# A change to a kernel

A Trainium2 kernel in raw Bass. Each change is traced through the code before it is run; then its result is given, and at the end why.

## The inputs

From the reference program:

~~~python
D_MODEL = 1024
BATCH = 1
SEQ = 1024
DEPTH = 1
HEAD_DIM = 64
BLK = 128
CONV_CH = D_MODEL // 4
CONV_K = 31
SWA_HEADS = 4
SWA_KV_HEADS = 2
SWA_WINDOW = 128
RET_HEADS = 4
RET_QK = 64
RET_V = 128
NSA_HEADS = 4
NSA_CMP_LEN = 32
NSA_CMP_STRIDE = 16
NSA_CMP_HIDDEN = 256
NSA_SLC_LEN = 64
NSA_TOPN = 8
NSA_WINDOW = 512
NSA_FORCE = 1e4
N_EXPERTS = 64
TOP_K = 6
N_GROUPS = 8
TOPK_GROUPS = 4
D_EXPERT = D_MODEL // 4
ROUTE_SCALE = 2.5
MOE_BLK = 128
N_BRANCH = 4
ALPHA = (2 * DEPTH) ** 0.25
BETA = (8 * DEPTH) ** -0.25
LN_EPS = 1e-5
NEG_INF = -1e30
IN_WIDTHS = (
    2 * CONV_CH,
    SWA_HEADS * HEAD_DIM, SWA_KV_HEADS * HEAD_DIM, SWA_KV_HEADS * HEAD_DIM,
    RET_HEADS * RET_QK, RET_HEADS * RET_QK, RET_HEADS * RET_V, RET_HEADS * RET_V,
    NSA_HEADS * HEAD_DIM,
    HEAD_DIM, HEAD_DIM, HEAD_DIM, HEAD_DIM, HEAD_DIM, HEAD_DIM,
    3 * NSA_HEADS,
    N_BRANCH * D_MODEL,
)
kernel_name = 'hybrid_conv_swa_retention_nsa_moe_deepnorm'
~~~

The reference program's inputs, by name, type and shape:

~~~text
x: float32 [1, 1024, 1024]
w_in: float32 [1, 1024, 7308]
conv_dw: float32 [1, 31, 256]
conv_db: float32 [1, 256]
conv_ln_g: float32 [1, 256]
conv_ln_b: float32 [1, 256]
swa_sink: float32 [1, 4]
ret_gn_g: float32 [1, 512]
ret_gn_b: float32 [1, 512]
nsa_pe_k: float32 [1, 32, 64]
nsa_w1_k: float32 [1, 2048, 256]
nsa_w2_k: float32 [1, 256, 64]
nsa_pe_v: float32 [1, 32, 64]
nsa_w1_v: float32 [1, 2048, 256]
nsa_w2_v: float32 [1, 256, 64]
p_conv: float32 [1, 256, 1024]
p_swa: float32 [1, 256, 1024]
p_ret: float32 [1, 512, 1024]
p_nsa: float32 [1, 256, 1024]
w_out: float32 [1, 1024, 1024]
ln1_g: float32 [1, 1024]
ln1_b: float32 [1, 1024]
router_w: float32 [1, 64, 1024]
router_b: float32 [1, 64]
moe_wg: float32 [1, 64, 1024, 256]
moe_wu: float32 [1, 64, 1024, 256]
moe_wd: float32 [1, 64, 256, 1024]
sh_wg: float32 [1, 1024, 256]
sh_wu: float32 [1, 1024, 256]
sh_wd: float32 [1, 256, 1024]
ln2_g: float32 [1, 1024]
ln2_b: float32 [1, 1024]
~~~

## The kernel

This version passes the check below. Parts that the changes do not touch are left out, as marked.

~~~python
from contextlib import ExitStack
# ... lines 2 to 8 stand in the diff
S = 1024
KD = D // P
NT = S // P
HALF = 512
CONV_K, CONV_C = 31, 2
DH = 64
NCMP, CMP_LEN, CMP_STRIDE, CMP_HID = 63, 32, 16, 256
NSLC, SLC = 16, 64
E, NG, TOPG, TOPK, FE = 64, 8, 4, 6, 256
# ... lines 18 to 20 left out
ROUTE = 2.5
# ... lines 22 to 25 left out
MAXB = 128
# ... lines 27 to 33 left out
def constants():
# ... lines 35 to 65 left out
    return {k: np.ascontiguousarray(v, dtype=np.float32) for k, v in out.items()}
def constants_moe():
    r = np.arange(P)[:, None]
    out = {}
# ... lines 70 to 80 stand in the diff
    return {k: np.ascontiguousarray(v, dtype=np.float32) for k, v in out.items()}
def packed(tables):
    at, offs = 0, {}
# ... lines 84 to 242 left out
def bcast(ap, axis, n):
    ap = ap.unsqueeze(axis)
    shape = list(ap.shape)
    shape[axis] = n
    return ap.broadcast_to(shape)
class Order:
    def __init__(self, eng, sem):
        self.eng, self.sem, self.n = eng, sem, 0
# ... lines 251 to 254 left out
def front(nc, d, c_ap, c_at, yt, gates, y_done, half_merged, wo_in, piece_in, sem, keep):
    with ExitStack() as ctx:
        work_at = (nc.sbuf_base + 31) // 32 * 32
        def sb(name, shape, dt=F32):
            return ctx.enter_context(nc.sbuf_tensor(name, shape, dt))
        cst = sb('a_const', [P, c_ap.shape[1]])
        def const(name):
            at, width = c_at[name]
            return cst[:, at:at + width]
# ... lines 264 to 289 left out
        bank = [ctx.enter_context(nc.psum_tensor(f'a_bank{i}', [P, HALF], F32)) for i in range(8)]
# ... lines 291 to 346 left out
        W = work_at
        work = [nc.alloc_sbuf_tensor_at(f'work{i}', [P, KD * S], F32, offset=W + 4 * KD * S * i)[:, :] for i in range(2)]
        merged, w_out = (w.rearrange('p (k s) -> p k s', k=KD) for w in work)
# ... lines 350 to 531 left out
        def _(pe):
            def quarter(q):
                c, h, part = q // 4, q // 2 % 2, q % 2
# ... lines 535 to 556 left out
            for item in SCHEDULE:
# ... lines 558 to 589 left out
                elif what == 'ret_a':
# ... lines 591 to 605 left out
                    for e in range(2):
                        rows = slice(64 * e, 64 * e + 64)
# ... lines 608 to 660 left out
                elif what == 'hidden':
# ... lines 662 to 664 left out
                    for l in range(item[1], item[1] + HID_STEP):
                        for kv in range(2):
                            rows = slice(64 * kv, 64 * kv + 64)
# ... lines 668 to 683 left out
                elif what == 'cmp_score':
# ... lines 685 to 688 left out
                    for h in range(4):
                        rows = slice(64 * (h % 2), 64 * (h % 2) + 64)
# ... lines 691 to 694 left out
                elif what == 'score':
# ... lines 696 to 706 left out
                    L = pr['nb'] * P
                    for at in range(0, L, HALF):
                        w = min(HALF, L - at)
                        for e in range(2):
                            rows = slice(64 * e, 64 * e + 64)
# ... lines 712 to 714 left out
                elif what == 'pv':
# ... lines 716 to 722 left out
                    first = blocks[0] == 0 and kind != 'sel'
# ... lines 724 to 756 left out
        def _(act):
# ... lines 758 to 786 left out
            for item in SCHEDULE:
# ... lines 788 to 868 left out
                elif what == 'exp':
                    u = item[1]
                    (pr, h), s = unit(u), u % SLOTS
                    L = pr['nb'] * P
# ... lines 873 to 915 left out
        def _(dve):
# ... lines 917 to 920 left out
            for item in SCHEDULE:
# ... lines 922 to 995 left out
                elif what == 'ret_b':
# ... lines 997 to 1003 left out
                    else:
                        for e in range(2):
                            rows = slice(64 * e, 64 * e + 64)
# ... lines 1007 to 1046 left out
                elif what == 'max':
                    u = item[1]
                    (pr, h), s = unit(u), u % SLOTS
                    kind, n, L = pr['kind'], pr['n'], pr['nb'] * P
                    if u == 0:
                        order.after(dve.tensor_scalar(sink8[:, :], sink8[:, :], 8.0, None, ALU.mult))
                    table = {'swa': const('dist_swa'), 'win': const('dist_win'), 'sel': dist_n[:, 0:L]}[kind]
                    table = table[:, table.shape[1] - L:]
# ... lines 1055 to 1070 left out
                elif what == 'norm':
                    u = item[1]
                    (pr, h), s = unit(u), u % SLOTS
                    kind, n, L = pr['kind'], pr['n'], pr['nb'] * P
# ... lines 1075 to 1088 left out
                elif what == 'fill' and item[2] == 'pe':
                    dve.wait_ge(fill_out, item[1] + 1)
                    src = kcvc.rearrange('p (i l) -> p l i', l=CMP_STRIDE)
                    for part in range(2):
                        rows = slice(CMP_STRIDE * part, CMP_STRIDE * (part + 1))
# ... lines 1094 to 1144 left out
            for j in range(KD):
                for h in range(2):
# ... lines 1147 to 1157 left out
                                order.after(ins)
                    ins.then_inc(half_merged, 1)
        return work
# ... lines 1161 to 1167 stand in the diff
        x1_n = x1[:, 0:NT * D].rearrange('p (n d) -> p n d', d=D)
        x1_t = x1[:, NT * D + NU * D:2 * NT * D].rearrange('p (t k c) -> p t k c', t=NU, c=P)
        spare = x1[:, 2 * NT * D:2 * NT * D + 2048]
        scores = sb('scores', [P, NT, E])
# ... lines 1172 to 1177 left out
        bank = [ctx.enter_context(nc.psum_tensor(f'e_bank{i}', [P, HALF], F32)) for i in range(8)]
        s_gu = sh[:, 0:4096].rearrange('p (k f) -> p k f', k=KD)
        s_d = sh[:, 4096:6144].rearrange('p (k n) -> p k n', k=2)
        def const(name):
            at, width = c_at[name]
            return cst[:, at:at + width]
# ... lines 1184 to 1187 left out
        hidden, silu, u_sb = (norm1[:, 512 * i:512 * (i + 1)].rearrange('p (s f) -> p s f', s=2) for i in range(3))
        hid_t = [a.rearrange('p (j c) -> p j c', j=2) for a in (norm1[:, 1536:1792], work[:, 2048:2304])]
        n_blk, end_blk, le, ek = (norm1[:, 1792 + 64 * i:1792 + 64 * (i + 1)] for i in range(4))
# ... lines 1191 to 1204 left out
        u_hi = nc.alloc_sbuf_tensor_at('u_hi', [P, 2, 2, 2, FE], F32R, offset=work_at + 4 * 6 * D)
        x_hi = nc.alloc_sbuf_tensor_at('x_g_hi', [P, 2, KD, P], F32R, offset=work_at + 4 * 2 * D)
        x_lo = nc.alloc_sbuf_tensor_at('x_g_lo', [P, 4, P], F32R, offset=sh_at + 16 * D + 16 * P)
        u_lo = [nc.alloc_sbuf_tensor_at(f'u_lo{j}', [P, 2, 2, FE], F32R, offset=at) for j, at in enumerate(
# ... lines 1209 to 1230 stand in the diff
        e_in, s_gu_done = sem('early_in'), sem('s_gu_done')
        x_in = acc_row_in = piece_in
        ln_in, id_in = sem('ln_in'), sem('id_in')
# ... lines 1234 to 1238 left out
        d_hi_ready, d_lo_ready, h_hi_ready = sem('d_hi_ready'), sem('d_lo_ready'), sem('h_hi_ready')
        zero_set, zero_in = sem('zero_set'), sem('zero_in')
        scattered = [sem('scattered0'), sem('scattered1')]
# ... lines 1242 to 1250 stand in the diff
        x_scaled, acc_rest, last_done = sem('x_scaled'), sem('acc_rest'), sem('last_done')
# ... lines 1252 to 1264 stand in the diff
        def trips(eng):
            eng.wait_ge(tab_ready, 1)
            return eng.value_load(table[0:1, 2 * MAXB:2 * MAXB + 1], min_val=1, max_val=MAXB // 2 - 4)
# ... lines 1268 to 1274 stand in the diff
            return u.rearrange('p m k f -> p m (k f)')
        @block.sync
        def _(sp):
# ... lines 1278 to 1286 left out
            def up_landed(s, turn):
                sp.wait_ge(w_gu_in[s], 32 * turn + 32)
                sp.sem_inc(gu_landed, 1)
# ... lines 1290 to 1307 left out
            sp.dma_start(g1, d['ln1_g'].broadcast_to([P, D])).then_inc(ln_in, 16)
            sp.dma_start(b1, d['ln1_b'].broadcast_to([P, D])).then_inc(ln_in, 16)
            sp.dma_start(cst[:, :], consts_moe).then_inc(e_in, 16)
            sp.dma_start(rb[:, :], d['router_b'].broadcast_to([P, E])).then_inc(e_in, 16)
# ... lines 1312 to 1321 left out
            for t in range(NT):
                if t == NT - 1:
                    sp.wait_ge(mix_done, NT)
                    load_up(0, 0)
# ... lines 1326 to 1331 stand in the diff
            up_landed(0, 0)
            up_landed(1, 0)
# ... lines 1334 to 1347 left out
            for k in range(E - 4, E):
                step(k, k % 4, k // 4)
                if k == E - 3:
                    sp.wait_ge(gu_blocks, blocks_until(E - 4) + 2)
# ... lines 1352 to 1361 left out
            for t in range(NT):
                sp.dma_start(rows2[:, t, :], acc[t * P:(t + 1) * P, :]).then_inc(acc_row_in[t], 16)
            for t in range(NT - 1):
                sp.wait_ge(row_done, t + 1)
                sp.dma_start(out[0, t * P:(t + 1) * P, :], rows2[:, t, :]).then_inc(out_stored, 16)
            for h in range(2):
                cols = slice(h * HALF, (h + 1) * HALF)
                sp.wait_ge(last_done, h + 1)
                sp.dma_start(out[0, S - P:S, cols], rows2[:, NT - 1, cols]).then_inc(out_stored, 16)
            sp.wait_ge(out_stored, 16 * (NT + 1))
        @block.gpsimd
        def _(pool):
            def gather(s, blk):
                pool.wait_ge(idx_ready, blk + 1)
                if not isinstance(blk, int) or blk >= 2:
                    pool.wait_ge(xt_done, blk)
                pool.sem_inc(gathers, 1)
                pool.indirect_dma_start(out=x_g[:, s, :], out_offset=None, in_=x1d[:, :],
                                        in_offset=bass.IndirectOffsetOnAxis(ap=idx[:, s:s + 1], axis=0),
                                        bounds_check=S - 1, oob_is_err=False).then_inc(gathered[s], 16)
            def shared_hidden(t):
                s = t % 2
                pool.wait_ge(s_silu, t + 1)
                if t >= 2:
# ... lines 1386 to 1404 stand in the diff
                        gather(k, k)
                pool.wait_ge(s_y, t + 1)
                pool.tensor_tensor(s_acc[:, s, :], s_acc[:, s, :], s_row[:, s, :], ALU.add).then_inc(s_acc_ready, 1)
                pool.wait_ge(s_acc_ready, t + 1)
                pool.dma_start(acc[t * P:(t + 1) * P, :], s_acc[:, s, :]).then_inc(acc_in[s], 16)
# ... lines 1410 to 1414 left out
            def body(b, s, i, ahead=True):
# ... lines 1416 to 1418 left out
                pool.wait_ge(so_ready, b + 2)
                pool.wait_ge(scattered[s], 16 * i + 16)
                pool.sem_inc(gathers, 1)
                pool.indirect_dma_start(out=(acc, acc_odd)[s][:, :], out_offset=bass.IndirectOffsetOnAxis(ap=idx_out[:, s:s + 1], axis=0),
# ... lines 1423 to 1429 stand in the diff
            for s in range(2):
                body(2 * n + s, s, n, ahead=False)
# ... lines 1432 to 1436 left out
            for t in range(NT):
                pool.wait_ge(acc_row_in[t], 48)
                pool.dma_start(out=rows2[:, t, :], in_=acc_odd[t * P:(t + 1) * P, :], accum_op=ALU.add).then_inc(odd_in[t], 16)
            pool.wait_ge(ln_in2, 32)
            for t in range(NT - 1):
                pool.wait_ge(gained, t + 1)
                pool.tensor_tensor(rows2[:, t, :], rows2[:, t, :], b2, ALU.add).then_inc(row_done, 1)
        @block.tensor
        def _(pe):
# ... lines 1446 to 1455 left out
            def shared_up(t, part=None):
                s = t % 2
                if t >= 2 and part != 1:
                    pe.wait_ge(s_silu, t - 1)
                for k in range(KD) if part is None else range(4 * part, 4 * part + 4):
                    ins = pe.matmul(bank[s][:, :], turned_x1(t)[:, k, :], (s_gu if t < NU else tail_gu)[:, k, :], start=k == 0,
                                    stop=k == KD - 1)
                if part != 0:
                    ins.then_inc(s_gu_done, 1)
# ... lines 1465 to 1488 left out
            def up(blk, s, e, part):
                if part == 0:
                    pe.wait_ge(gu_landed, e + 1)
                    pe.wait_ge(xgt_ready, blk + 1)
                    pe.wait_ge(h_ready, blk + 1)
                split = part == 1 and not (isinstance(blk, int) and blk == 0)
                if split:
                    pe.wait_ge(u_lo_dve, 3 * blk)
                out = bank[s][:, :].rearrange('p (m f) -> p m f', m=2)
                for k in range(4 * part, 4 * part + 4):
                    if split:
                        j, i = divmod(k - 4, 2)
                        hi, lo = x_hi[:, s, k, :], x_lo[:, k - 4, :]
                        pe.matmul(out, hi, u_hi[:, j, :, i, :], start=False, stop=False)
                        pe.matmul(out, hi, u_lo[j][:, :, i, :], start=False, stop=False)
                        ins = pe.matmul(out, lo, u_hi[:, j, :, i, :], start=False, stop=k == KD - 1)
                    else:
                        ins = pe.matmul(out, x_gt[:, s, k, :],
                                        w_gu[:, bass.ds(e & 3, 1), :, k, :].rearrange('p a m f -> p (a m) f'),
                                        start=k == 0, stop=k == KD - 1)
                if part == 1:
                    ins.then_inc(gu_blocks, 1)
            def down(b, s):
                pe.wait_ge(d_lo_ready, 2 * b + 2)
                pe.wait_ge(ht_ready, b + 2)
                pe.wait_ge(y_act, b + 1)
                for h in range(2):
                    cols = slice(h * HALF, (h + 1) * HALF)
                    for j in range(2):
                        for i, (x, w) in enumerate(((h_hi, d_hi), (h_hi, d_lo), (h_lo, d_hi))):
# ... lines 1519 to 1543 stand in the diff
                if t:
                    pe.wait_ge(scored, t)
                for k in range(KD):
                    ins = pe.matmul(bank[6][:, t * E:(t + 1) * E], turned_x1(t)[:, k, :], r_t[:, k, :],
# ... lines 1548 to 1557 left out
            def blocks():
                pe.wait_ge(ek_done, 1)
                for i in range(2):
                    pe.matmul(bank[5][0:1, i * MAXB:(i + 1) * MAXB], ek[:, i:i + 1], ident, start=True, stop=True)
                pe.matmul(bank[5][0:1, 2 * MAXB:2 * MAXB + 1], ek[:, 2:3], const('ones')[:, 0:1], start=True,
                          stop=True).then_inc(tab_done, 1)
# ... lines 1564 to 1578 left out
            pe.wait_ge(half_merged, 2 * KD)
            pe.wait_ge(wo_in, 64)
# ... lines 1581 to 1593 left out
            pe.wait_ge(pre_read, NT - 1)
            shared_up(0)
# ... lines 1596 to 1608 stand in the diff
            blocks()
# ... lines 1610 to 1618 stand in the diff
            shared_down(2)
            shared_turn(3)
# ... lines 1621 to 1634 stand in the diff
                    ins = pe.transpose(bank[6][:, j * P:(j + 1) * P],
                                       hidden[:, s, :].rearrange('p (c k) -> p k c', k=2)[:, j, :], ident)
                ins.then_inc(ht_done, 1)
                if not ahead1:
                    pe.wait_ge(tail_in, 48)
# ... lines 1640 to 1648 stand in the diff
                down(b, s)
            turn(1, 1, 16)
            pe.wait_ge(words_ready, 1)
# ... lines 1652 to 1669 left out
        def _(act):
# ... lines 1671 to 1677 left out
            def up_high(slot, j):
                act.activation(up_part(u_hi[:, j, :, :, :]), up_weights(slot, j), ACT.Copy).then_inc(u_hi_ready, 1)
# ... lines 1680 to 1743 left out
            def tail_gated(t):
                act.wait_ge(s_gu_done, t + 1)
                act.activation(silu[:, t % 2, :], bank[t % 2][:, 0:FE], ACT.Silu).then_inc(s_silu, 1)
# ... lines 1747 to 1756 left out
            def body(b, s, i, ahead1=True, ahead=True):
                w = word_of(act, b)
                down_high(b, w & 63)
                act.wait_ge(ht_done, b + 3)
                act.activation(h_hi, bank[6][:, 0:2 * P].rearrange('p (j c) -> p j c', j=2), ACT.Copy
                               ).then_inc(h_hi_ready, 1)
                if ahead1:
                    gated(b + 1, 1 - s)
# ... lines 1765 to 1774 stand in the diff
                act.activation(y_out[:, s, HALF:D], bank[3][:, :], ACT.Copy).then_inc(y_act, 1)
            act.wait_ge(words_ready, 1)
# ... lines 1777 to 1782 left out
            def deviation(t):
                act.wait_ge(mv_done2, t + 1)
                act.activation(sd[:, t % 2:t % 2 + 1], mv[:, t % 2, 1:2], ACT.Sqrt, bias=eps[:, 0:1]).then_inc(sd_done2, 1)
# ... lines 1786 to 1812 left out
        def _(dve):
# ... lines 1814 to 1818 left out
            def normed1(t):
                s, row = t % 2, x1_n[:, t, :]
# ... lines 1821 to 1835 left out
                dve.tensor_tensor(row, row, b1, ALU.add).then_inc(x1_done, 1)
            def chosen(n):
# ... lines 1838 to 1852 left out
                X(dve.match_replace(cut, top, cand, -3e38))
                X(dve.tensor_scalar(mask[:, n, :], cut[:, 0:E], -3e38, None, ALU.is_equal))
                if n:
                    dve.tensor_tensor(run[:, n, :], run[:, n - 1, :], mask[:, n, :], ALU.add).then_inc(mask_done, 1)
# ... lines 1857 to 1888 stand in the diff
            X(dve.reduce_sum(n_blk[:, :], c8, AX.X))
            X(dve.memset(end_blk[:, :], 1.0))
            X(dve.tensor_tensor_scan(le[:, :], end_blk[:, :], n_blk[:, :], 0.0, ALU.mult, ALU.add))
            dve.tensor_copy(ends[:, :], le[0:1, :])
            X(dve.tensor_scalar(end_blk[:, :], le[:, :], const('row'), None, ALU.is_le))
            X(dve.reduce_sum(ek[:, 0:1], end_blk[:, :], AX.X))
            X(dve.tensor_tensor(end_blk[:, :], end_blk[:, :], n_blk[:, :], ALU.mult))
            X(dve.reduce_sum(ek[:, 1:2], end_blk[:, :], AX.X))
# ... lines 1897 to 1947 stand in the diff
                dve.tensor_tensor(up_part(u_lo[0]), up_weights(slot, 0), up_part(u_hi[:, 0, :, :, :]).bitcast(F32),
                                  ALU.subtract).then_inc(u_lo_dve, 1)
                dve.wait_ge(u_hi_ready, 2 * blk)
                dve.tensor_tensor(up_part(u_lo[1]), up_weights(slot, 1), up_part(u_hi[:, 1, :, :, :]).bitcast(F32),
                                  ALU.subtract).then_inc(u_lo_dve, 1)
            def row_low(blk, s):
                dve.wait_ge(xgt_ready, blk + 1)
                dve.tensor_tensor(x_lo[:, :, :], bank[5][:, :].rearrange('p (k c) -> p k c', k=4),
                                  x_hi[:, s, 4:8, :].bitcast(F32), ALU.subtract).then_inc(u_lo_dve, 1)
            def down_low(b, slot):
                for j in range(2):
                    dve.wait_ge(d_hi_ready, 2 * b + j + 1)
                    dve.tensor_tensor(d_lo[:, j, :], w_d[:, bass.ds(slot, 1), j, :].rearrange('p a f -> p (a f)'),
                                      d_hi[:, j, :].bitcast(F32), ALU.subtract).then_inc(d_lo_ready, 1)
                dve.wait_ge(h_hi_ready, b + 1)
                dve.tensor_tensor(h_lo, bank[6][:, 0:2 * P].rearrange('p (j c) -> p j c', j=2), h_hi.bitcast(F32),
# ... lines 1964 to 2001 stand in the diff
            def tail_hidden(t):
                dve.wait_ge(s_silu, t + 1)
                dve.tensor_tensor(hidden[:, t % 2, :], bank[t % 2][:, FE:2 * FE], silu[:, t % 2, :], ALU.mult
# ... lines 2005 to 2007 left out
            dve.wait_ge(ht_done, 2 * n + 3)
            tail_hidden(4)
            dve.wait_ge(ht_done, 2 * n + 4)
# ... lines 2011 to 2013 left out
            dve.wait_ge(ln_in2, 32)
            def scales(t):
                s = t % 2
                dve.wait_ge(sd_done2, t + 1)
# ... lines 2018 to 2023 left out
            for t in range(NT):
# ... lines 2025 to 2039 left out
                dve.bn_aggr(mv[:, s, :], stats[:, s, :, :]).then_inc(mv_done2, 1)
# ... lines 2041 to 2047 left out
            for h in range(2):
                cols = slice(h * HALF, (h + 1) * HALF)
                X(dve.tensor_tensor(rows2[:, NT - 1, cols], rows2[:, NT - 1, cols], g2[:, cols], ALU.mult))
                dve.tensor_tensor(rows2[:, NT - 1, cols], rows2[:, NT - 1, cols], b2[:, cols], ALU.add).then_inc(last_done, 1)
def program(nc, d, consts, c_at, consts_moe, e_at, out):
    yt = nc.dram_tensor('yt', (10, P, S), F32, kind='Internal').ap()
# ... lines 2054 to 2059 stand in the diff
        d = dict(d, ident=consts_moe[:, e_at['ident'][0]:e_at['ident'][0] + P])
        used = []
        def sem_mixers(name):
            used.append(nc.alloc_semaphore(name=name))
            return used[-1]
        y_done, half_merged, wo_in, piece_in = sem('y_done'), sem('half_merged'), sem('wo_in'), [sem(f'piece_in{i}') for i in range(8)]
        work = front(nc, d, consts, c_at, yt, gates, y_done, half_merged, wo_in, piece_in, sem_mixers, sem)
        for i in range(2):
            rings_at = (nc.sbuf_base + 31) // 32 * 32
            ctx.enter_context(nc.sbuf_tensor(f'held{i}', [P, KD * S], F32))
        merged, w_out = (w.rearrange('p (k s) -> p k s', k=KD) for w in work)
        assert nc.sbuf_base == rings_at + 4 * KD * S
# ... lines 2072 to 2078 stand in the diff
    nc = bacc.Bacc('TRN2', target_bir_lowering=False, num_devices=1)
    (c_tab, c_at), (e_tab, e_at) = packed(constants()), packed(constants_moe())
    arrays = {f'in_{k}': np.ascontiguousarray(inputs[k]) for k in IN_NAMES}
# ... lines 2082 to 2087 left out
~~~

## The check

Each version is built for the chip and then run in the instruction-level simulator with its race detector on. The run must end, and the outputs must be finite and agree with the reference within bounds. A version can fail by a data race, a semaphore race, a deadlock, NaN or inf, wrong values, a read of memory that it has not written, or a refusal by the build. The simulator fills memory that was never written with NaN and refuses most reads of bytes that still belong to an earlier tile. The race detector takes semaphore waits and drains, with what follows from them, as order. Queue order serves between TensorE's matmuls and transposes, except in the row-tile case below; on another engine it does not order a compute instruction's write after an earlier compute instruction's read, whatever the distance. It also counts as data races, when nothing orders them, two engines on one PSUM bank and 32-partition quadrant, reads included; two matmuls from different row tiles of one tiling mode into one bank and quadrant; and two Pool instructions in which different Q7 cores both read or both write the same 16 partitions, the cores being counted from each operand's start partition. A wait on an engine's compute instruction covers its earlier compute instructions. Most reads of SBUF or PSUM bytes last written under another tensor's name are refused, padding included.

## Change 1, to the kernel above

~~~diff
--- before.py
+++ after.py
@@ -2,7 +2,7 @@
 import numpy as np
 import concourse.bass as bass
 from concourse import mybir
-F32, F32R, I32, BF16 = mybir.dt.float32, mybir.dt.float32r, mybir.dt.int32, mybir.dt.bfloat16
+F32, F32R, I32 = mybir.dt.float32, mybir.dt.float32r, mybir.dt.int32
 ALU, ACT, AX = mybir.AluOpType, mybir.ActivationFunctionType, mybir.AxisListType
 P = 128
 D = 1024
@@ -70,11 +70,9 @@
     out['ident'] = np.eye(P)
     out['before'] = (r < np.arange(P)[None, :])
     out['ones'] = np.ones((P, P))
-    out['rank'] = np.tile(np.arange((NT + 1) * P)[None, :], (P, 1))
-    out['tile_tok'] = np.tile(P * np.arange(NT)[None, :] - 1024.0, (P, 1))
+    out['token'] = P * np.arange(NT)[None, :] + r
     out['row'] = r
-    out['neg_row'] = -1.0 * r
-    out['row_dummy'] = r + 1024.0
+    out['expert1'] = np.tile(np.arange(E)[None, :] + 1.0, (P, 1))
     out['even'] = (r % 2 == 0) & (r > 0)
     out['steps'] = np.tile(np.where(np.arange(8) > 0, P * np.arange(8), -1)[None, :], (P, 1))
     out['lower'] = np.tile((np.arange(8)[None, :] < np.arange(8)[:, None]).reshape(1, -1), (P, 1))
@@ -1161,7 +1159,7 @@
 CMP_FILL = next(item[1] for item in SCHEDULE if item[0] == 'fill' and item[2] == 'cmp')
 EARLY_LOADS = 16 * 5
 SPLIT = [(0, 2), (2, 4), (4, 8), (8, 10)]
-def back(nc, d, c_at, merged, w_out, work, rings_at, half_merged, wo_in, piece_in, consts_moe, x1d, acc, acc_odd, x1, out, sem):
+def back(nc, d, c_at, merged, w_out, work, rings_at, half_merged, wo_in, piece_in, consts_moe, x1d, acc, acc_odd, slots, x1, out, sem):
     with ExitStack() as ctx:
         def sb(name, shape, dt=F32):
             return ctx.enter_context(nc.sbuf_tensor(name, shape, dt))
@@ -1209,22 +1207,21 @@
             (sh_at + 20 * D, spare_at))]
         x_gt = work[:, 2048:4096].rearrange('p (s k c) -> p s k c', s=2, c=P)
         g2, b2 = (w_gu[:, 1, 1, 4 * i:4 * i + 4, :].rearrange('p k f -> p (k f)') for i in range(2))
-        zero_at = (nc.sbuf_base + 31) // 32 * 32
-        one_hot = sb('one_hot', [P, 2, NT, P], BF16)
-        assert nc.sbuf_base == zero_at + 4 * D
-        zero = nc.alloc_sbuf_tensor_at('zero', [P, D], F32, offset=zero_at)[:, :]
-        mask, run, pos = (spare[:, 512 * i:512 * (i + 1)].rearrange('p (n e) -> p n e', n=NT) for i in range(3))
+        zero = sb('zero', [P, D])[:, :]
+        slots_sb = sb('slots_sb', [P, (NT + 1) * E, 2], I32)
+        mask, run = (spare[:, 512 * i:512 * (i + 1)].rearrange('p (n e) -> p n e', n=NT) for i in range(2))
+        picked = spare[:, 1024:1024 + TOPK * E].rearrange('p (i e) -> p i e', i=TOPK)
         small = lambda at, width: spare[:, 1536 + at:1536 + at + width]
-        biased, t8, cand, cut, gate_w = small(0, E), small(64, E), small(128, E + 2), small(194, E + 2), small(260, E)
+        biased, t8, cand, cut, key = small(0, E), small(64, E), small(128, E + 2), small(194, E + 2), small(260, E)
         gs, cut_g, top_g, top, g_sum = small(324, 12), small(336, 12), small(348, 8), small(356, 8), small(364, 1)
+        key_top, gate6 = small(366, 8), small(374, TOPK)
         steps = work[:, 0:512].rearrange('p (e s) -> p e s', s=8)
-        info = sb('info', [P, NT, E, 6], BF16)
+        entry, place = sb('entry', [P, NT, TOPK, 2], I32), sb('place', [P, NT, TOPK], I32)
         table, ends = sb('table', [1, 2 * MAXB + 1], I32), sb('ends', [1, E], I32)
-        words = sb('words', [1, MAXB - 4], I32)
-        table_f, words_f = work[0:1, 3072:3072 + 2 * MAXB], work[0:1, 3072 + 2 * MAXB:3072 + 3 * MAXB - 4]
-        found, idx_f = sb('found', [P, 2, 6]), sb('idx_f', [P, 1])
-        row_gate = sb('row_gate', [P, 4])
-        idx_kept, idx, idx_out = sb('idx_kept', [P, 2], I32), sb('idx', [P, 2], I32), sb('idx_out', [P, 2], I32)
+        words = sb('words', [1, MAXB - 2], I32)
+        table_f = work[0:1, 3072:3072 + 2 * MAXB]
+        row_gate = sb('row_gate', [P, 2])
+        idx, idx_out = sb('idx', [P, 2], I32), sb('idx_out', [P, 2], I32)
         rows2 = x1[:, NT * D:2 * NT * D].rearrange('p (n d) -> p n d', d=D)
         tail_t = u_sb.rearrange('p s (j c) -> p s j c', j=2)
         scale, shift = sb('ln2_scale', [P, NT]), sb('ln2_shift', [P, NT])
@@ -1242,9 +1239,9 @@
         odd_in = [sem(f'odd_in{t}') for t in range(NT)]
         words_ready, u_hi_ready, u_lo_pool, u_lo_dve = (sem('words_ready'), sem('u_hi_ready'), sem('u_lo_pool'),
                                                         sem('u_lo_dve'))
-        d_order, mask_done, pos_done, ek_done, tab_done, tab_ready, route_ready = (
-            sem('d_order'), sem('mask_done'), sem('pos_done'), sem('ek_done'), sem('tab_done'), sem('tab_ready'),
-            sem('route_ready'))
+        d_order, mask_done, counted, ek_done, tab_done, tab_ready, placed, slots_put, slots_in, slots_set, key_read = (
+            sem('d_order'), sem('mask_done'), sem('counted'), sem('ek_done'), sem('tab_done'), sem('tab_ready'),
+            sem('placed'), sem('slots_put'), sem('slots_in'), sem('slots_set'), sem('key_read'))
         s_silu, s_h, s_ht, s_ht_out, s_down, s_y, s_acc_ready = (
             sem(n) for n in ('s_silu', 's_h', 's_ht', 's_ht_out', 's_down', 's_y', 's_acc_ready'))
         acc_in = [sem('acc_in0'), sem('acc_in1')]
@@ -1252,13 +1249,13 @@
         w_gu_in, w_d_in = ([sem(f'{n}{i}') for i in range(4)] for n in ('w_gu_in', 'w_d_in'))
         gathered = [sem('gathered0'), sem('gathered1')]
         gu_landed, d_landed, gu_blocks, d_blocks = sem('gu_landed'), sem('d_landed'), sem('gu_blocks'), sem('d_blocks')
-        oh_ready, idx_done, idx_ready, xt_done, xgt_ready, sg_ready, h_ready, ht_done, ht_ready, \
+        idx_ready, gate_ready, xt_done, xgt_ready, sg_ready, h_ready, ht_done, ht_ready, \
             y_act, gathers, so_ready = (
-                sem(n) for n in ('oh_ready', 'idx_done', 'idx_ready', 'xt_done', 'xgt_ready', 'sg_ready',
+                sem(n) for n in ('idx_ready', 'gate_ready', 'xt_done', 'xgt_ready', 'sg_ready',
                                  'h_ready', 'ht_done', 'ht_ready', 'y_act', 'gathers', 'so_ready'))
         scale_done, normed, gained = sem('scale_done'), sem('normed'), sem('gained')
-        ln_in2, mv_done2, sd_done2, row_done, out_stored, f_order = (
-            sem(n) for n in ('ln_in2', 'mv_done2', 'sd_done2', 'row_done', 'out_stored', 'f_order'))
+        ln_in2, mv_done2, sd_done2, row_done, out_stored = (
+            sem(n) for n in ('ln_in2', 'mv_done2', 'sd_done2', 'row_done', 'out_stored'))
         block = ctx.enter_context(nc.Block())
         CREDIT = ((gu_blocks, 2), (d_blocks, 2), (h_ready, 2), (ht_done, 2), (y_act, 1), (xt_done, 1),
                   (ht_ready, 1), (so_ready, 1))
@@ -1268,7 +1265,7 @@
         def expert_of(eng, b):
             return eng.value_load(table[0:1, bass.ds(b, 1)], min_val=0, max_val=E - 1)
         def word_of(eng, c):
-            return eng.value_load(words[0:1, bass.ds(c, 1)], min_val=0, max_val=9 * 2 ** 18 - 1)
+            return eng.value_load(words[0:1, bass.ds(c, 1)], min_val=0, max_val=2 ** 20 - 1)
         def up_weights(slot, j):
             return w_gu[:, bass.ds(slot, 1), :, 4 + 2 * j:6 + 2 * j, :].rearrange('p a m k f -> p (a m) (k f)')
         def up_part(u):
@@ -1326,6 +1323,9 @@
                 sp.wait_ge(x1_done, t + 1)
                 sp.dma_start(x1d[t * P:(t + 1) * P, :], x1_n[:, t, :]).then_inc(x1_stored, 16)
             load_up(1, 1)
+            sp.wait_ge(slots_put, 16 * NT * TOPK)
+            sp.dma_start(slots_sb[:, 0:NT * E, :].rearrange('p (j e) w -> p j (e w)', e=E),
+                         slots.rearrange('(j p e) w -> p j (e w)', j=NT, e=E)).then_inc(slots_in, 16)
             for t in range(NU, NT):
                 sp.wait_ge(x_scaled, t - NU + 1)
                 sp.dma_start(acc[t * P:(t + 1) * P, :], x1_n[:, t, :]).then_inc(acc_rest, 16)
@@ -1386,19 +1386,37 @@
                     pool.wait_ge(s_ht, t - 1)
                 pool.tensor_tensor(hidden[:, s, :], silu[:, s, :], u_sb[:, s, :], ALU.mult).then_inc(s_h, 1)
             pool.memset(zero, 0.0).then_inc(zero_set, 1)
+            pool.memset(slots_sb[:, :, 0], 4 * S)
+            pool.memset(slots_sb[:, :, 1], 0).then_inc(slots_set, 1)
             pool.wait_ge(zero_set, 1)
+            pool.wait_ge(slots_set, 1)
+            pool.dma_start(slots.rearrange('(p c) w -> p (c w)', p=P),
+                           slots_sb[:, 0:NT * E, :].rearrange('p c w -> p (c w)')).then_inc(zero_in, 16)
             pool.wait_ge(mix_done, 1)
             pool.dma_start(x1d[S:S + P, :], zero).then_inc(zero_in, 16)
             pool.dma_start(acc[S:S + P, :], zero).then_inc(scattered[0], 16)
             pool.dma_start(acc_odd[S:S + P, :], zero).then_inc(scattered[1], 16)
             for t in range(NT):
                 pool.dma_start(acc_odd[t * P:(t + 1) * P, :], zero).then_inc(zero_in, 16)
+            def place_rows(n):
+                pool.wait_ge(placed, n + 1)
+                for i in range(TOPK):
+                    pool.indirect_dma_start(out=slots[:, :],
+                                            out_offset=bass.IndirectOffsetOnAxis(ap=place[:, n, i:i + 1], axis=0),
+                                            in_=entry[:, n, i, :], in_offset=None, bounds_check=S * E - 1,
+                                            oob_is_err=False).then_inc(slots_put, 16)
+            pool.wait_ge(zero_in, 16 * NT + 32)
+            for n in range(NT - 2):
+                place_rows(n)
             pool.wait_ge(mix_done, NT)
             shared_hidden(0)
             for t in range(NU):
                 s = t % 2
                 if t + 1 < NU:
                     shared_hidden(t + 1)
+                if t == 0:
+                    place_rows(NT - 2)
+                    place_rows(NT - 1)
                 if t == 1:
                     pool.wait_ge(x1_stored, 16 * NT)
                     for k in range(2):
@@ -1423,7 +1441,6 @@
                                         in_=y_out[:, s, :], in_offset=None, bounds_check=S - 1, oob_is_err=False,
                                         compute_op=ALU.add
                                         ).then_inc(scattered[s], 16)
-            pool.wait_ge(zero_in, 16 * NT + 16)
             with pool.Fori(0, n) as i:
                 for s in range(2):
                     body(2 * i + s, s, i)
@@ -1519,25 +1536,17 @@
                             ins = pe.matmul(bank[2 + h][:, :], x[:, j, :], w[:, j, cols], start=j == 0 and i == 0,
                                             stop=j == 1 and i == 2)
                 ins.then_inc(d_blocks, 1)
-            def find(blk, s, e):
-                if isinstance(blk, int):
-                    pe.wait_ge(route_ready, 1)
-                pe.wait_ge(oh_ready, blk + 1)
-                if not isinstance(blk, int) or blk >= 1:
-                    pe.wait_ge(idx_ready, blk)
-                for t in range(NT):
-                    ins = pe.matmul(bank[7][:, 8 * s:8 * s + 6], one_hot[:, s, t, :],
-                                    info[:, t, bass.ds(e, 1), :].rearrange('p a b -> p (a b)'), start=t == 0, stop=t == NT - 1)
-                ins.then_inc(idx_done, 1)
             def counts(n):
                 pe.wait_ge(mask_done, n + 1)
+                if n:
+                    pe.wait_ge(key_read, n)
                 o = bank[7][:, n * E:(n + 1) * E]
                 ins = pe.matmul(o, const('before'), mask[:, n, :], start=True, stop=n == 0)
                 if n:
                     ins = pe.matmul(o, const('ones'), run[:, n - 1, :], start=False, stop=True)
                 if n == NT - 1:
                     ins = pe.matmul(bank[5][:, 0:E], const('ones'), run[:, n, :], start=True, stop=True)
-                    ins.then_inc(pos_done, 1)
+                ins.then_inc(counted, 1)
             def router(t):
                 pe.wait_ge(r_ready, 1)
                 pe.wait_ge(x1_t_out, t + 1)
@@ -1596,13 +1605,13 @@
             router(NT - 2)
             counts(NT - 4)
             turn_x1(NT - 1)
+            shared_up(1, 0)
             counts(NT - 3)
-            shared_up(1, 0)
             router(NT - 1)
             shared_up(1, 1)
+            counts(NT - 2)
             shared_turn(0)
             shared_up(2, 0)
-            counts(NT - 2)
             counts(NT - 1)
             shared_up(2, 1)
             shared_down(0)
@@ -1610,9 +1619,7 @@
             shared_turn(1)
             shared_up(3, 0)
             n = trips(pe)
-            e_first = [expert_of(pe, blk) for blk in range(3)]
-            find(0, 0, e_first[0])
-            find(1, 1, e_first[1])
+            e_first = expert_of(pe, 0)
             shared_up(3, 1)
             shared_down(1)
             shared_turn(2)
@@ -1621,14 +1628,12 @@
             shared_down(3)
             pe.wait_ge(s_ht_out, NU)
             turn(0, 0, 16)
-            find(2, 0, e_first[2])
             for part in range(2):
-                up(0, 0, e_first[0], part)
+                up(0, 0, e_first, part)
             pe.wait_ge(s_y, NU)
             def body(b, s, i, ahead1=True, ahead=True):
                 if ahead1:
-                    w = word_of(pe, b + 1)
-                    e_up, e_find = w & 63, (w >> 6) & 63
+                    e_up = word_of(pe, b + 1) & 63
                 pe.wait_ge(h_ready, b + 3)
                 pe.wait_ge(ht_ready, b + 1)
                 for j in range(2):
@@ -1640,9 +1645,6 @@
                     shared_up(NU)
                 if ahead1:
                     up(b + 1, 1 - s, e_up, 0)
-                if ahead:
-                    find(b + 3, 1 - s, e_find)
-                if ahead1:
                     up(b + 1, 1 - s, e_up, 1)
                 if ahead:
                     turn(b + 2, s, 16 * i + 32)
@@ -1765,10 +1767,10 @@
                 else:
                     tail_gated(NU)
                 if ahead:
-                    act.wait_ge(gu_landed, ((w >> 6) & 63) + 1)
-                    up_high((w >> 6) & 3, 0)
+                    act.wait_ge(gu_landed, ((w >> 10) & 63) + 1)
+                    up_high((w >> 10) & 3, 0)
                     turned(b + 2, s)
-                    up_high((w >> 6) & 3, 1)
+                    up_high((w >> 10) & 3, 1)
                 act.wait_ge(d_blocks, b + 3)
                 act.wait_ge(scattered[s], 16 * i + 16)
                 act.activation(y_out[:, s, 0:HALF], bank[2][:, :], ACT.Copy)
@@ -1857,32 +1859,37 @@
                 else:
                     dve.tensor_copy(run[:, 0, :], mask[:, 0, :]).then_inc(mask_done, 1)
                 dve.wait_ge(mask_done, n + 1)
-            def weighed(n):
-                X(dve.tensor_tensor(gate_w, scores[:, n, :], mask[:, n, :], ALU.mult))
-                X(dve.reduce_sum(g_sum, gate_w, AX.X))
+            def put(n):
+                dve.wait_ge(counted, n + 1)
+                dve.scalar_tensor_tensor(key, bank[7][:, n * E:(n + 1) * E], float(E), const('expert1'), ALU.mult, ALU.add
+                                         ).then_inc(key_read, 1)
+                dve.wait_ge(key_read, n + 1)
+                X(dve.tensor_tensor(key, key, mask[:, n, :], ALU.mult))
+                X(dve.max(key_top, key))
+                X(dve.tensor_tensor(picked, bcast(key, 1, TOPK), bcast(key_top[:, 0:TOPK], 2, E), ALU.is_equal))
+                X(dve.tensor_tensor(picked, picked, bcast(scores[:, n, :], 1, TOPK), ALU.mult))
+                X(dve.reduce_sum(gate6, picked, AX.X))
+                X(dve.reduce_sum(g_sum, gate6, AX.X))
                 X(dve.reciprocal(g_sum, g_sum))
-                X(dve.tensor_scalar(gate_w, gate_w, g_sum, ROUTE, ALU.mult, ALU.mult))
-                for part in (3, 4, 5):
-                    X(dve.tensor_copy(info[:, n, :, part], gate_w))
-                    if part < 5:
-                        X(dve.tensor_tensor(gate_w, gate_w, info[:, n, :, part], ALU.subtract))
+                dve.tensor_scalar(place[:, n, :], key_top[:, 0:TOPK], -1.0, None, ALU.add)
+                dve.tensor_scalar(entry[:, n, :, 1].bitcast(F32), gate6, g_sum, ROUTE, ALU.mult, ALU.mult).then_inc(placed, 1)
             dve.wait_ge(half_merged, 2 * KD)
             dve.wait_ge(ln_in, 32)
             for t in range(NT):
                 normed1(t)
                 if t == 1:
                     dve.wait_ge(e_in, EARLY_LOADS)
-                    dve.tensor_copy(info[:, :, :, 0], bcast(const('tile_tok'), 2, E))
-                    dve.tensor_copy(info[:, :, :, 1], bcast(const('row').broadcast_to([P, NT]), 2, E))
-                    dve.memset(info[:, :, :, 2], 1.0)
+                    dve.tensor_copy(entry[:, :, :, 0], bcast(const('token'), 2, TOPK))
+                if t >= 4:
+                    put(t - 4)
                 if t >= 2:
                     chosen(t - 2)
-                    weighed(t - 2)
             chosen(NT - 2)
-            weighed(NT - 2)
+            put(NT - 4)
+            put(NT - 3)
             chosen(NT - 1)
-            weighed(NT - 1)
-            dve.wait_ge(pos_done, 1)
+            put(NT - 2)
+            put(NT - 1)
             c8 = steps
             X(dve.tensor_copy(le[:, :], bank[5][:, 0:E]))
             X(dve.tensor_tensor(c8, bcast(le[:, :], 2, 8), bcast(const('steps'), 1, E), ALU.is_gt))
@@ -1897,51 +1904,28 @@
             X(dve.tensor_scalar(ek[:, 3:4], ek[:, 0:1], float(E), 8.0, ALU.is_ge, ALU.mult))
             X(dve.tensor_tensor(ek[:, 1:2], const('row'), ek[:, 1:2], ALU.subtract))
             X(dve.tensor_scalar(ek[:, 1:2], ek[:, 1:2], ek[:, 3:4], 8.0, ALU.max, ALU.min))
-            X(dve.tensor_scalar(ek[:, 1:2], ek[:, 1:2], float(P), None, ALU.mult))
             X(dve.tensor_scalar(ek[:, 2:3], ek[:, 3:4], 8.0, const('even'), ALU.is_lt, ALU.mult))
-            dve.tensor_scalar(ek[:, 0:1], ek[:, 0:1], float(E - 1), None, ALU.min).then_inc(ek_done, 1)
-            X(dve.scalar_tensor_tensor(pos, bank[7][:, :].rearrange('p (n e) -> p n e', n=NT), 4096.0, mask, ALU.add,
-                                       ALU.mult))
-            dve.tensor_scalar(pos, pos, -4096.0, None, ALU.add)
+            X(dve.tensor_scalar(ek[:, 0:1], ek[:, 0:1], float(E - 1), None, ALU.min))
+            dve.scalar_tensor_tensor(ek[:, 1:2], ek[:, 1:2], float(E), ek[:, 0:1], ALU.mult, ALU.add).then_inc(ek_done, 1)
             dve.wait_ge(tab_done, 1)
             dve.tensor_copy(table[:, :], bank[5][0:1, 0:2 * MAXB + 1]).then_inc(tab_ready, 1)
             n = trips(dve)
-            dve.nop().then_inc(route_ready, 1)
-            def one_hots(blk, s, w=None):
-                if w is None:
-                    e = expert_of(dve, blk)
-                    first = dve.value_load(table[0:1, bass.ds(blk + MAXB, 1)], min_val=0, max_val=NT * P)
-                else:
-                    e, first = (w >> 12) & 63, (w >> 18).with_bounds(min_val=0, max_val=NT) * P
-                ranks = const('rank')[:, bass.ds(first, P)]
-                if not isinstance(blk, int) or blk >= 2:
-                    dve.wait_ge(idx_done, blk - 1)
-                dve.tensor_tensor(one_hot[:, s, :, :], bcast(ranks, 1, NT),
-                                  pos[:, :, bass.ds(e, 1)].broadcast_to([P, NT, P]), ALU.is_equal).then_inc(oh_ready, 1)
-            def keep_rows(s):
-                dve.tensor_copy(row_gate[:, 2 + s:3 + s], row_gate[:, s:s + 1])
-                return dve.tensor_copy(idx_kept[:, s:s + 1], idx[:, s:s + 1])
-            def rows(blk, s):
-                dve.wait_ge(idx_done, blk + 1)
+            def slot_word(column, slot):
+                return slots_sb[:, bass.ds(slot.with_bounds(min_val=0, max_val=(NT + 1) * E - 1), 1), column:column + 1].rearrange(
+                    'p a w -> p (a w)')
+            def take_idx(blk, s, slot):
                 if not isinstance(blk, int) or blk >= 2:
                     dve.wait_ge(xt_done, blk)
-                    if not isinstance(blk, int):
-                        dve.wait_ge(so_ready, blk - 2)
-                    keep_rows(s)
-                wait_f(dve.tensor_copy(found[:, s, :], bank[7][:, 8 * s:8 * s + 6]), blk, 1)
-                wait_f(dve.scalar_tensor_tensor(idx_f[:, :], found[:, s, 2:3], const('neg_row'), found[:, s, 0:1],
-                                                ALU.mult, ALU.add), blk, 2)
-                dve.reduce_sum(row_gate[:, s:s + 1], found[:, s, 3:6], AX.X)
-                dve.tensor_scalar(idx[:, s:s + 1], idx_f[:, :], found[:, s, 1:2], const('row_dummy'), ALU.add, ALU.add
-                                  ).then_inc(idx_ready, 1)
-            def wait_f(ins, blk, k):
-                ins.then_inc(f_order, 1)
-                dve.wait_ge(f_order, 2 * blk + k)
+                dve.tensor_copy(idx[:, s:s + 1], slot_word(0, slot)).then_inc(idx_ready, 1)
+            def take_gate(blk, s, slot):
+                if not isinstance(blk, int) or blk >= 2:
+                    dve.wait_ge(h_ready, blk + 1)
+                dve.tensor_copy(row_gate[:, s:s + 1], slot_word(1, slot).bitcast(F32)).then_inc(gate_ready, 1)
             def hide(blk, s):
                 dve.wait_ge(sg_ready, blk + 1)
                 dve.wait_ge(ht_done, blk + 1)
-                dve.wait_ge(idx_ready, blk + 3)
-                dve.scalar_tensor_tensor(hidden[:, s, :], bank[s][:, FE:2 * FE], row_gate[:, 2 + s:3 + s], silu[:, s, :],
+                dve.wait_ge(gate_ready, blk + 1)
+                dve.scalar_tensor_tensor(hidden[:, s, :], bank[s][:, FE:2 * FE], row_gate[:, s:s + 1], silu[:, s, :],
                                          ALU.mult, ALU.mult).then_inc(h_ready, 1)
             def up_low(blk, slot):
                 dve.wait_ge(u_hi_ready, 2 * blk - 1)
@@ -1964,38 +1948,34 @@
                                   ALU.subtract).then_inc(ht_ready, 1)
             def body(b, s, i, ahead1=True, ahead=True):
                 w = word_of(dve, b)
+                if ahead:
+                    v = word_of(dve, b + 1) >> 10
+                    take_idx(b + 3, 1 - s, v)
                 down_low(b, w & 3)
-                if ahead:
-                    rows(b + 3, 1 - s)
-                elif ahead1:
-                    dve.wait_ge(so_ready, b + 1)
-                    keep_rows(1 - s).then_inc(idx_ready, 1)
                 if ahead1:
                     hide(b + 1, 1 - s)
                 if ahead:
-                    one_hots(b + 4, s, w)
+                    take_gate(b + 3, 1 - s, v)
                     row_low(b + 2, s)
-                    up_low(b + 2, (w >> 6) & 3)
+                    up_low(b + 2, (w >> 10) & 3)
                 dve.wait_ge(scattered[s], 16 * i + 16)
-                dve.tensor_copy(idx_out[:, s:s + 1], idx_kept[:, s:s + 1]).then_inc(so_ready, 1)
-            dve.wait_ge(zero_in, 16 * NT + 16)
-            one_hots(0, 0)
-            one_hots(1, 1)
+                dve.tensor_copy(idx_out[:, s:s + 1], slot_word(0, w & 1023)).then_inc(so_ready, 1)
             X(dve.tensor_copy(table_f, bank[5][0:1, 0:2 * MAXB]))
-            rows(0, 0)
-            rows(1, 1)
-            L = MAXB - 4
-            X(dve.scalar_tensor_tensor(words_f, table_f[:, 2:2 + L], 64.0, table_f[:, 0:L], ALU.mult, ALU.add))
-            X(dve.scalar_tensor_tensor(words_f, table_f[:, 4:4 + L], 4096.0, words_f, ALU.mult, ALU.add))
-            dve.scalar_tensor_tensor(words[:, :], table_f[:, MAXB + 4:MAXB + 4 + L], 2048.0, words_f, ALU.mult, ALU.add
-                                     ).then_inc(words_ready, 1)
-            one_hots(2, 0)
-            rows(2, 0)
-            up_low(1, expert_of(dve, 1) & 3)
+            L = MAXB - 2
+            dve.scalar_tensor_tensor(words[:, :], table_f[:, MAXB + 2:2 * MAXB], 1024.0, table_f[:, MAXB:MAXB + L], ALU.mult,
+                                     ALU.add).then_inc(words_ready, 1)
+            dve.wait_ge(words_ready, 1)
+            w = word_of(dve, 0)
+            v = word_of(dve, 1)
+            dve.wait_ge(slots_in, 16)
+            for k, slot in enumerate((w & 1023, v & 1023)):
+                take_idx(k, k, slot)
+                take_gate(k, k, slot)
+            take_idx(2, 0, w >> 10)
+            up_low(1, v & 3)
             hide(0, 0)
-            one_hots(3, 1)
+            take_gate(2, 0, w >> 10)
             row_low(1, 1)
-            dve.wait_ge(words_ready, 1)
             with dve.Fori(0, n) as i:
                 for s in range(2):
                     body(2 * i + s, s, i)
@@ -2054,6 +2034,7 @@
     gates = nc.dram_tensor('gates', (KD, 4, P, S), F32, kind='Internal').ap()
     x1d = nc.dram_tensor('x1d', (S + P, D), F32, kind='Internal').ap()
     acc, acc_odd = (nc.dram_tensor(k, (S + P, D), F32, kind='Internal').ap() for k in ('acc', 'acc_odd'))
+    slots = nc.dram_tensor('slots', (S * E, 2), I32, kind='Internal').ap()
     with ExitStack() as ctx:
         def sem(name):
             return ctx.enter_context(nc.semaphore(name))
@@ -2072,7 +2053,7 @@
         x1 = ctx.enter_context(nc.sbuf_tensor('x1', [P, 2 * KD * S + 2048], F32))
         nc.clear_and_free_semaphores(used)
         nc.all_engine_barrier()
-        back(nc, d, e_at, merged, w_out, work[0], rings_at, half_merged, wo_in, piece_in, consts_moe, x1d, acc, acc_odd, x1, out, sem)
+        back(nc, d, e_at, merged, w_out, work[0], rings_at, half_merged, wo_in, piece_in, consts_moe, x1d, acc, acc_odd, slots, x1, out, sem)
 def kernel(**inputs):
     import concourse.bacc as bacc
     from concourse.bass_utils import run_bass_kernel_spmd
~~~

### Trace

1. The diff in order.
- Constants: `rank`, `tile_tok`, `neg_row` and `row_dummy` go; `token` [128,8] and `expert1` [128,64] come.
- `back` takes DRAM `slots` (65536,2).
- SBUF: `one_hot`, `info`, `pos`, `found`, `idx_f` and `idx_kept` go. `zero` gets its own bytes; `slots_sb`, `picked`, `key`, `key_top`, `gate6`, `entry`, `place` come. `words` has 126 entries.
- Semaphores: `counted`, `placed`, `slots_put`, `slots_in`, `slots_set`, `key_read`, `gate_ready` come.
- SP loads `slots` after `slots_put`. Pool fills `slots` and scatters 48 times.
- PE: `find` goes; `counts` waits on `key_read` and signals each tile (banks 7, 5).
- ACT: word shift 6 becomes 10.
- DVE: `put`, `take_idx`, `take_gate` replace `weighed`, `one_hots`, `rows`.

2. Space. `one_hot` was 2·8·128·2 = 4096 B, as `zero` is now. `info` 6144 B goes; `slots_sb` 576·2·4 = 4608, `entry` 384 and `place` 192 come. The constants lose over 4 KiB. The footprint falls. In `spare`, `picked` covers 1024..1407 and `gate6` ends at 1536+380 = 1916 of 2048: no overlap with `key` (1796..1859), `g_sum` (1900) or `key_top` (1902..1909).

3. Are the keys exact and unique? `key` = rank·64 + e + 1, at most 1023·64+64 = 65536, exact in fp32. Masking leaves six distinct positive values, so the first six of `dve.max` are those. `place` is key−1, at most 65535, the bound used. `picked` selects one score per key, `gate6` sums it, and the normaliser is the sum of six. The arithmetic holds.

4. DVE hazards in `put`. `place` reads `key_top` without `X`; can the next `dve.max` overwrite it unordered? The next `put` first waits `key_read` n+2, raised by a later DVE instruction, and a wait covers earlier ones. The same wait covers `gate6` and `g_sum`. `placed` sits on the write of `entry`, after `place`, so Pool's wait covers both and the token column.

5. Bank 7. `put(n)` reads after `counted` n+1; `counts(n+1)` waits `key_read` n+1 before writing. PE and DVE therefore alternate. `start=True` clears the written-bits of the bank, but every earlier group is closed and the data stays, as the Trainium skill's PSUM page states. For n=7 `counted` 8 is on the bank 5 matmul, so `put(7)` orders the `le` copy that lost `pos_done`.

6. Can PE and DVE deadlock? The order of `counts(0..3)` is in left-out lines, so only the visible tail is tested. `counts(4)` needs `key_read` 4, from `put(3)` at DVE t=7, before `chosen(5)`. `counts(5)` needs `put(4)`, after `chosen(6)`, which needs `router(6)`, issued earlier on PE. `put(5)` follows. `chosen(7)` needs `router(7)`, which comes after `counts(5)`. `counts(6)` needs `put(5)`; `counts(7)` needs `put(6)`, which needs `counted` 7. Each waits only backward.

7. Pool in that chain. It waits `placed` 6 before `shared_hidden(0)`; `put(5)` needs `counts(5)`, which PE issues before `shared_turn(0)`. At t=0 it waits `placed` 8; PE reaches `counts(7)` after `shared_turn(0)` (hidden 0 made) and `shared_up(2,0)` (needs `s_silu` 1). The chain ends.

8. SP. All eight x1 stores precede its wait for `slots_put` 16·8·6 = 768, so Pool's `x1_stored` wait is served. Pool issues the last scatters at t=0, before the gathers at t=1, which need `slots_in` through DVE. No cycle.

9. Filling of `slots`. `zero_in` receives 1+1+8 = 10 increments of 16 = 160; Pool waits 16·8+32 = 160, before any scatter. That wait also ends the DMA reading `slots_sb`, so SP's later overwrite is ordered through `slots_put`. Are the 48 unordered scatters a race? Each (rank, expert) is one row, and no destination repeats within or between scatters. The DMA page warns only about repeated indices and overlapping writes. SP waits for the full count, as that page asks.

10. Layout. Source `(j p e)` puts rank j·128+p at partition p, column j·64+e. `ek[:,1]` is clamped to j·64+e; a padding block has j=8, e=63, giving 575 of 576. Columns 512..575 are written by Pool memsets, ordered to DVE through `slots_set`, `zero_in`, scatters and `slots_in`. They give index 4096 and gate 0. Index 4096 is out of bounds in both gather and scatter and skipped, as the old r+1024 was; whether `x_g` has finite bytes is in left-out lines, for both versions.

11. Words. Slot(b+2)·1024 + slot(b) ≤ 575·1024+575 = 589375, below 2^20 and 2^24. Slices `MAXB+2:256` and `MAXB:MAXB+126` both hold 126. The low six bits are the expert, since 64 divides j·64. PE `word(b+1) & 63` is e(b+1); ACT `(w >> 10) & 63` is e(b+2); DVE `v` is slot(b+3). With n ≤ 60 index b+1 stays below 126.

12. Buffers in the DVE loop. Prologue: `take_idx(2)` waits `xt_done` 2, block 0's turn plus the credit. That turn needs gather 0, released by `take_idx(0)`. `take_gate(2)` waits `h_ready` 3 = credit 2 plus `hide(0)`. Body b: `take_gate(b+3)` waits b+4, raised by `hide(b+1)`, the last reader of that `row_gate` slot. `hide(b+1)` needs `gate_ready` b+2, while b+3 was reached earlier. `take_idx(b+3)` at the head of the body waits for turn b+1, already required by `row_low(b+1)` in body b−1.

13. Does removing `find` expose bank 5 or `table_f`? PE's `turn(0)` waits for gather 0, which waits `idx_ready`; DVE raises that after `X` on the `table_f` copy and after its wait on `words_ready`. So the bank 5 read and the `work` columns 3072.. are finished before PE or ACT reuse them. `u_lo[1]` over `mask`/`run` comes after `counted` 8. The final `zero_in` wait of Pool is replaced by the earlier, larger one.

14. Operands. Pool touches only SBUF and DRAM; DVE int32 copies are below 2^24; the gate is bitcast F32 to F32, so its bits are kept. The riskiest new access is the set of unordered scatters into `slots` followed by SP's read, closed by `sp.wait_ge(slots_put, 16 * NT * TOPK)` and the unique rows. No fault is found; the forecast is a pass, with residual doubt in the left-out `counts(0..3)` placement and how scatters are judged.

Verdict before the run: it passes the check (chance of passing: 80 in 100).

### Result

The version passed the check. It also gave the right result on a Trainium2 chip.

## Why change 1 passed

A near version failed with a data race:

~~~text
PsumBankConflict: PSUM bank conflict (core 0): PE WRITE(e_bank7) and the earlier DVE READ(e_bank7) both use PSUM bank 7, partitions 0-31, and nothing orders them: the earlier instruction is DVE instruction #1331 and engine PE is only synchronized with DVE instructions through #1301.
[cut]
~~~

From that version to this one:

~~~diff
--- before.py
+++ after.py
@@ -1240,7 +1240,7 @@
         words_ready, u_hi_ready, u_lo_pool, u_lo_dve = (sem('words_ready'), sem('u_hi_ready'), sem('u_lo_pool'),
                                                         sem('u_lo_dve'))
-        d_order, mask_done, counted, ek_done, tab_done, tab_ready, placed, slots_put, slots_in, slots_set = (
+        d_order, mask_done, counted, ek_done, tab_done, tab_ready, placed, slots_put, slots_in, slots_set, key_read = (
             sem('d_order'), sem('mask_done'), sem('counted'), sem('ek_done'), sem('tab_done'), sem('tab_ready'),
-            sem('placed'), sem('slots_put'), sem('slots_in'), sem('slots_set'))
+            sem('placed'), sem('slots_put'), sem('slots_in'), sem('slots_set'), sem('key_read'))
         s_silu, s_h, s_ht, s_ht_out, s_down, s_y, s_acc_ready = (
             sem(n) for n in ('s_silu', 's_h', 's_ht', 's_ht_out', 's_down', 's_y', 's_acc_ready'))
@@ -1539,4 +1539,6 @@
             def counts(n):
                 pe.wait_ge(mask_done, n + 1)
+                if n:
+                    pe.wait_ge(key_read, n)
                 o = bank[7][:, n * E:(n + 1) * E]
                 ins = pe.matmul(o, const('before'), mask[:, n, :], start=True, stop=n == 0)
@@ -1604,11 +1606,11 @@
             counts(NT - 4)
             turn_x1(NT - 1)
+            shared_up(1, 0)
             counts(NT - 3)
-            shared_up(1, 0)
             router(NT - 1)
             shared_up(1, 1)
+            counts(NT - 2)
             shared_turn(0)
             shared_up(2, 0)
-            counts(NT - 2)
             counts(NT - 1)
             shared_up(2, 1)
@@ -1860,5 +1862,7 @@
             def put(n):
                 dve.wait_ge(counted, n + 1)
-                X(dve.scalar_tensor_tensor(key, bank[7][:, n * E:(n + 1) * E], float(E), const('expert1'), ALU.mult, ALU.add))
+                dve.scalar_tensor_tensor(key, bank[7][:, n * E:(n + 1) * E], float(E), const('expert1'), ALU.mult, ALU.add
+                                         ).then_inc(key_read, 1)
+                dve.wait_ge(key_read, n + 1)
                 X(dve.tensor_tensor(key, key, mask[:, n, :], ALU.mult))
                 X(dve.max(key_top, key))
@@ -1877,8 +1881,8 @@
                     dve.wait_ge(e_in, EARLY_LOADS)
                     dve.tensor_copy(entry[:, :, :, 0], bcast(const('token'), 2, TOPK))
+                if t >= 4:
+                    put(t - 4)
                 if t >= 2:
                     chosen(t - 2)
-                if t >= 4:
-                    put(t - 4)
             chosen(NT - 2)
             put(NT - 4)
~~~

The place most easily broken is PSUM bank 7. `put(n)` on DVE reads columns `n * E:(n + 1) * E` of `bank[7]`, while PE's `counts(n + 1)` writes other columns of the same bank across all quadrants. Disjoint columns do not help. The PSUM page and the message both judge by bank and 32-partition quadrant.

`dve.wait_ge(counted, n + 1)` orders only the read after the matmul. `mask_done` does not supply the other direction. `counts(n)` waits for `chosen(n)`, and `put(n - 1)` comes after `chosen(n)` in DVE's stream. The line that closes it is `pe.wait_ge(key_read, n)` under `if n:`, with `then_inc(key_read, 1)` on the very instruction that reads the bank. So `put(n - 1)` has finished its read before `counts(n)` writes.

The near version signalled that read only through `X` and had no such PE wait. Its message names a PE write and an earlier DVE read of `e_bank7`, with PE synchronized with DVE only through #1301 while the read is #1331. The pair is likely the `key` read of one tile and a later `counts` matmul. The message prints no source line.

The trace in hindsight. Step 5 decided it: PE waits `key_read` n+1 before `counts(n+1)` writes bank 7. Step 6 showed that this wait closes no cycle in the printed tail.

Step 9 is false in "The DMA page warns only about repeated indices and overlapping writes". That page also says that below 512 B the SDMA does a read-modify-write, and it warns about accumulating DMAs. Each scattered entry here is 8 bytes, beside other entries. The chip run gave the right result, which shows no harm in that run but is no guarantee of order.

The placement of `counts(0..3)` and the contents of `x_g` for skipped rows rested on left-out lines. The pass settles both for the check, and it settles how the detector judges the 48 scatters.

To carry over. When a vector read of a PSUM bank is placed between matmuls that fill other columns of that bank in the same 32-partition quadrants, check both directions: the read is ordered after the matmul, and the next matmul after the read, for instance by a wait for a semaphore raised by the read or by a later compute instruction of that engine.
